# A change to a kernel

A Trainium2 kernel in Tile. Each change is traced through the code before it is run; then its result is given, and at the end why.

## The inputs

From the reference program:

~~~python
D_MODEL = 1024
BATCH = 1
SEQ = 128
DEPTH = 2
DEC_BATCH = 1
DEC_SEQ = 512
PAST_LEN = 256
GRID_W = 64
N_MIXERS = 2
N_NA_LAYERS = (DEPTH + 1) // 2
N_SSM_LAYERS = DEPTH // 2
NA_HEADS = 16
HEAD_DIM = D_MODEL // NA_HEADS
ATTN_SCALE = HEAD_DIM ** -0.5
WIN_R = 8
WIN_C = 16
Q_BLOCK_C = 16
KEY_BLOCK_C = 2 * WIN_C
ATTN_Q_BLOCK = 128
SSM_GROUP = 16
SSM_GROUPS = D_MODEL // SSM_GROUP
SSM_STATE = 64
N_DIR = 2
D_FF = -(-8 * D_MODEL // (3 * 256)) * 256
N_MOD = 6
EPS = 1e-6
kernel_name = "hybrid_natten_s5_diffusion_step"
~~~

The reference program's inputs, by name, type and shape:

~~~text
x_prompt: float32 [1, 128, 1024]
x_sample: float32 [1, 512, 1024]
cache_k: float32 [1, 1, 256, 16, 64]
cache_v: float32 [1, 1, 256, 16, 64]
state_ssm_re: float32 [1, 1, 2, 64, 64]
state_ssm_im: float32 [1, 1, 2, 64, 64]
c: float32 [1, 1024]
c_ctx: float32 [1024]
norm_mix: float32 [2, 1024]
norm_ffn: float32 [2, 1024]
ada_w: float32 [2, 1024, 6144]
ada_b: float32 [2, 6144]
na_w_qkv: float32 [1, 1024, 3072]
na_w_o: float32 [1, 1024, 1024]
na_q_gain: float32 [1, 64]
na_k_gain: float32 [1, 64]
na_rpb: float32 [1, 16, 15, 31]
ssm_lambda_re: float32 [1, 2, 64, 64]
ssm_lambda_im: float32 [1, 2, 64, 64]
ssm_log_step: float32 [1, 2, 64]
ssm_b_re: float32 [1, 2, 64, 64, 16]
ssm_b_im: float32 [1, 2, 64, 64, 16]
ssm_c_re: float32 [1, 2, 64, 16, 64]
ssm_c_im: float32 [1, 2, 64, 16, 64]
ssm_d: float32 [1, 1024]
ssm_w_glu: float32 [1, 1024, 2048]
ffn_w1: float32 [2, 1024, 2816]
ffn_w3: float32 [2, 1024, 2816]
ffn_w2: float32 [2, 2816, 1024]
~~~

## The kernel

This version passes the check below. Parts that the changes do not touch are left out, as marked.

~~~python
import math
from contextlib import ExitStack
import numpy as np
import concourse.bass as bass
import concourse.tile as tile
from concourse import mybir
from concourse.masks import make_identity
F32 = mybir.dt.float32
F32R = mybir.dt.float32r
BF16 = mybir.dt.bfloat16
F16 = mybir.dt.float16
I32 = mybir.dt.int32
AF = mybir.ActivationFunctionType
ALU = mybir.AluOpType
AX = mybir.AxisListType
PSUM = bass.MemoryType.PSUM
DRAM = bass.MemoryType.DRAM
P = 128
D = 1024
KT = D // P
NTOK = 640
HALF = 320
NCTX = 128
HEADS = 16
HD = 64
NPAIR = HEADS // 2
PAST = 256
DFF = 2816
FT = DFF // P
EPS = 1e-6
NEG = -1.0e30
GROUPS = 64
GC = 16
TC = 8
GT = P // GC
NST = 64
NCOL = 81
WROW = 82
NPW = 9
LC = 16
LL = 64
MAGIC = 12582912.0
INV2PI = 1.0 / (2.0 * math.pi)
PI_A = 6.28125
PI_B = float(np.float32(np.uint32(int(np.float32(2 * math.pi - 6.28125).view(np.uint32)) & 0xFFFFF000).view(np.float32)))
PI_C = float(np.float32(2 * math.pi - PI_A - PI_B))
# ... lines 47 to 49 left out
FF_CHUNKS = (8, 8, 6)
BW = 2 * 648 + 16
NP = 96
SH, SC, GA = 0, 1, 2
KEY0 = (0, 64, 192, 256)
VT = {-1: (0,), 0: (1, 2), 1: (5, 6), 2: (6, 7), 3: (3, 4)}
BTYPE = (0, 1, 1, 2)
def tail_order(n, tail=4):
    r = [(m, h) for m in range(n - tail) for h in range(2)]
    return r + [(m, h) for h in range(2) for m in range(n - tail, n)]
def head_order(n, head=2):
    return [(m, h) for h in range(2) for m in range(head)] + [(m, h) for m in range(head, n) for h in range(2)]
def psplit(ap):
    v = ap.rearrange("p (t j) -> p t j", j=LC + LL)
    return ((0, v[:, :, 0:LC]), (1, v[:, :, LC:]))
class Kernel:
    def __init__(self, tc, a, o, dbg=None, stop=None):
        self.tc, self.nc, self.a, self.o, self.dbg, self.stop = tc, tc.nc, a, o, dbg or {}, stop
    def load_w(self, src, nk):
        nc = self.nc
        raw = self.wraw.tile([P, KT, P], F32, tag="wraw", name="wraw")
        nc.sync.dma_start(raw[:, :nk, :], src)
        pool, tag = self.wsets[self.wi % len(self.wsets)]
        self.wi += 1
        wh = pool.tile([P, KT, P], F32R, tag="wh" + tag, name="wh")
        wl = pool.tile([P, KT, P], F32R, tag="wl" + tag, name="wl")
        nc.scalar.activation(wh[:, :nk, :], raw[:, :nk, :], AF.Copy)
        nc.vector.tensor_tensor(wl[:, :nk, :], raw[:, :nk, :], wh[:, :nk, :], op=ALU.subtract)
        return wh, wl
    def wpool(self, es, name, raw, sets):
        self.wraw = es.enter_context(self.tc.tile_pool(name=name + "r", bufs=raw, side="right", reuse_waits="tile"))
        p = es.enter_context(self.tc.tile_pool(name=name, bufs=1, side="right", reuse_waits="tile"))
        self.wsets = [(p, f"{name}{i}") for i in range(sets)]
        self.wi = 0
    def htiles(self, raw=False):
        tiles = [[self.hp.tile([P, 4 * 648], F32R, tag=tag, name=tag) for _ in range(2)] for tag in ("hh", "hl")]
        parts = [[t[k // 4][:, (k % 4) * 648 : (k % 4) * 648 + NTOK] for k in range(KT)] for t in tiles]
        return (parts, tiles) if raw else parts
    def btiles(self, n):
        parts = []
        for _ in range(2):
            t = [self.bp.tile([P, BW], F32R, tag="b", name="bt") for _ in range((n + 1) // 2)]
            parts.append([t[k // 2][:, (k % 2) * 648 : (k % 2) * 648 + NTOK] for k in range(n)])
        return parts
    def linear(self, ps, w, h, nk, c0, n):
        nc = self.nc
        i = 0
        for k in range(nk):
            for x, y in ((0, 0), (0, 1), (1, 0)):
                nc.tensor.matmul(ps, w[x][:, k, :], h[y][k][:, c0 : c0 + n], start=(i == 0), stop=(i == 3 * nk - 1))
                i += 1
    def rstd(self, pool, ms, n, dim, mult=None):
        nc = self.nc
        r0 = pool.tile([P, n], F32, tag="rs_a", name="rs_a", bufs=1)
        nc.scalar.activation(r0, ms, AF.Abs_reciprocal_sqrt, bias=self.eps, scale=1.0 / dim)
        t = pool.tile([P, n], F32, tag="rs_b", name="rs_b", bufs=1)
# ... lines 106 to 113 left out
    def ada(self, layer, which, fts):
        nc = self.nc
        for ft in fts:
            raw = self.adap.tile([P, D], F32, tag="adaw", name="adaw")
            nc.sync.dma_start(raw, self.a["ada"][layer, which * KT + ft])
            for cond in range(2):
                junk = self.adap.tile([P, D], BF16, tag="adaj", name="adaj", bufs=1)
                nc.vector.scalar_tensor_tensor(
                    junk, raw, 1.0, self.cs[:, cond, :], op0=ALU.mult, op1=ALU.mult,
                    accum_out=self.macc[:, layer, which, ft, cond : cond + 1],
                )
            b = self.adab[:, layer, which, ft : ft + 1]
            dst = self.mod[:, layer, which, ft, :]
            src = self.macc[:, layer, which, ft, :]
            if which in (1, 4):
                gn = self.normg[:, layer, which // 3, ft : ft + 1]
                nc.vector.tensor_scalar(dst, src, b, 1.0, op0=ALU.add, op1=ALU.add)
                nc.vector.tensor_scalar(dst, dst, gn, None, op0=ALU.mult)
            else:
                nc.vector.tensor_scalar(dst, src, b, None, op0=ALU.add)
    def modcol(self, layer, which, ft, cond):
        return self.mod[:, layer, which, ft, cond : cond + 1]
    def sumsq_add(self, acc, x, first):
        nc = self.nc
        if first:
            nc.scalar.activation(acc, x, AF.Square)
        else:
            s = self.npool.tile([P, HALF], F32, tag="xr", name="sq", bufs=4)
            nc.scalar.activation(s, x, AF.Square)
            nc.vector.tensor_tensor(acc, acc, s, op=ALU.add)
    def modulate(self, x, rs, layer, sub, k, segs):
        nc = self.nc
        t = self.npool.tile([P, HALF], F32, tag="xr", name="xr", bufs=4)
        nc.vector.tensor_tensor(t, x, rs, op=ALU.mult)
        for c, ti in segs(t):
            nc.vector.tensor_scalar(
                ti, ti, self.modcol(layer, 3 * sub + SC, k, c), self.modcol(layer, 3 * sub + SH, k, c),
                op0=ALU.mult, op1=ALU.add,
            )
        return t
    def split(self, hi, lo, x):
        self.nc.scalar.activation(hi, x, AF.Copy)
        self.nc.vector.tensor_tensor(lo, x, hi, op=ALU.subtract)
    def norm_ms(self, acc):
        ms = self.aux.tile([P, HALF], F32, tag="aux", name="ms")
        self.nc.tensor.matmul(ms, self.ones, acc, start=True, stop=True)
        return ms
    def norm_split(self, half, ms, xsrc, hh, hl, layer, sub, segs):
        c0 = half * HALF
        rs = self.rstd(self.npool, ms, HALF, float(D))
        for k in range(KT):
            h = self.modulate(xsrc(k, c0), rs, layer, sub, k, segs)
            self.split(hh[k][:, c0 : c0 + HALF], hl[k][:, c0 : c0 + HALF], h)
    def residual(self, x, m, c0, ps, gate_which, layer):
        nc = self.nc
        xs = x[:, m, c0 : c0 + HALF]
        for (c, xi), (_, pi) in zip(psplit(xs), psplit(ps)):
            nc.vector.scalar_tensor_tensor(xi, pi, self.modcol(layer, gate_which, m, c), xi, op0=ALU.mult, op1=ALU.add)
    def move(self, dst, src):
        self.nc.sync.dma_start(dst.bitcast(F32), src.bitcast(F32))
    def dump(self, name, ap):
        if name in self.dbg:
            self.nc.sync.dma_start(self.dbg[name], ap)
    def run(self):
        tc, nc, a = self.tc, self.nc, self.a
        with ExitStack() as es:
            pool = lambda name, bufs=1, **kw: es.enter_context(tc.tile_pool(name=name, bufs=bufs, **kw))
# ... lines 181 to 183 left out
            self.ident = cp.tile([P, P], F32, name="ident")
            make_identity(nc, self.ident)
            self.ones = cp.tile([P, P], F32, name="ones")
            nc.gpsimd.memset(self.ones, 1.0)
            self.eps = cp.tile([P, 1], F32, name="eps")
            nc.gpsimd.memset(self.eps, EPS)
            self.halfpi = cp.tile([P, 1], F32, name="halfpi")
            nc.gpsimd.memset(self.halfpi, math.pi / 2)
            x0 = self.xp.tile([P, KT, NTOK], F32, tag="x", name="x0")
            self.cs = cp.tile([P, 2, D], F32, name="cs")
            self.adab = cp.tile([P, 2, 6, KT], F32, name="adab")
            nc.sync.dma_start(self.adab, a["ada_b"])
            self.normg = cp.tile([P, 2, 2, KT], F32, name="normg")
            nc.sync.dma_start(self.normg, a["norms"])
            self.macc = cp.tile([P, 2, 6, KT, 2], F32, name="macc")
            self.mod = cp.tile([P, 2, 6, KT, 2], F32, name="mod")
            self.lt = cp.tile([P, 7, GROUPS], F32, name="lt")
            self.e16 = cp.tile([P, 2, GROUPS], F32, name="e16")
            with ExitStack() as l0:
                self.adap = l0.enter_context(tc.tile_pool(name="adap", bufs=2, side="right"))
                self.wpool(l0, "w0", 2, 4)
                ot = self.attention_layer(x0)
            with ExitStack() as l0:
                self.adap = l0.enter_context(tc.tile_pool(name="adapf", bufs=1, side="right", reuse_waits="tile"))
                self.wpool(l0, "wf", 2, 4)
                self.accp, self.bp = pool("accp", 2, reuse_waits="tile"), pool("bp", 8, reuse_waits="tile")
                self.npool = l0.enter_context(tc.tile_pool(name="npool", bufs=2, side="right", reuse_waits="tile"))
                self.sp = l0.enter_context(tc.tile_pool(name="sp", bufs=1, side="right", reuse_waits="tile"))
                with tc.tile_pool(name="mmo", bufs=7, space=PSUM) as self.mm:
# ... lines 213 to 221 left out
            with ExitStack() as l1:
                self.adap = l1.enter_context(tc.tile_pool(name="adap1", bufs=2))
                self.npool = l1.enter_context(tc.tile_pool(name="npool1", bufs=2))
                self.wpool(l1, "w1", 3, 5)
                with tc.tile_pool(name="mmg", bufs=7, space=PSUM) as self.mm:
# ... lines 227 to 232 left out
    def attention_layer(self, x0):
        tc, nc, a = self.tc, self.nc, self.a
        with ExitStack() as es:
            pool = lambda name, bufs=1, **kw: es.enter_context(tc.tile_pool(name=name, bufs=bufs, **kw))
# ... lines 237 to 241 left out
            self.gain = self.ap.tile([P, P], F32, name="gain", bufs=1)
            self.gcol = self.ap.tile([P, 2], F32, name="gcol", bufs=1)
            self.mhalf = self.ap.tile([P, 8], F32, name="mhalf", bufs=1)
# ... lines 245 to 249 left out
            self.jobs = iter(jobs)
            self.jw, self.jqk, self.jv = [], {}, {}
            self.start(x0)
            ot = self.xp.tile([P, NPAIR, NTOK], F32, tag="x", name="ot")
            self.job()
            for hp in range(NPAIR):
                self.attend(hp, ot)
                if hp < NPAIR - 1:
                    self.job()
                    if hp % 2:
                        self.job()
                if hp == 1:
                    self.ssm_lambda(self.ap)
                for wh in (GA, 4, 3):
                    self.ada(0, wh, (hp,))
            self.dump("ot", ot)
            return ot
    def start(self, x0):
        nc, a = self.nc, self.a
        h = self.h
        ct = self.ap.tile([P, KT, 2], F32, name="condt", bufs=1)
        nc.sync.dma_start(ct, a["cond_t"])
        cr = self.ap.tile([1, 2 * D], F32, tag="vp", name="condr", bufs=3)
# ... lines 273 to 279 left out
        for i in range(4):
            ps = self.psT.tile([P, 512], F32, tag="pt", name="csps")
            nc.tensor.matmul(ps, self.ones[0:1, :], cr[:, i * 512 : (i + 1) * 512], start=True, stop=True)
            nc.scalar.activation(self.cs.rearrange("p c d -> p (c d)")[:, i * 512 : (i + 1) * 512], ps, AF.Silu)
        ms = [self.psS.tile([P, 512], F32, tag="s", name="ms") for _ in range(2)]
        for k in range(KT):
            sq = self.ap.tile([P, 2, NTOK], F32, tag="qkl", name="sq0")[:, 0, :]
# ... lines 287 to 290 left out
        sh = [self.mm.tile([P, 512], F32, tag="mm", name="shps") for _ in range(2)]
        for k in range(KT):
            raw = self.ap.tile([P, D], F32, tag="vp", name="adas", bufs=3)
# ... lines 294 to 297 left out
        row = self.ap.tile([P, 2, 512], F32, tag="qkl", name="shrow")[:2]
        tp = self.psT.tile([P, 512], F32, tag="pt", name="shT")
# ... lines 300 to 307 left out
        rs = self.ap.tile([P, 2, NTOK], F32, tag="qkh", name="rs0")
# ... lines 309 to 318 left out
        (kind, i), w = self.jw.pop(0)
        self.jqk[0] = [self.ap.tile([P, 2, NTOK], F32R, tag=tag, name=tag) for tag in ("qkh", "qkl")]
        ps = [self.mm.tile([P, 512], F32, tag="mm", name="qkps") for _ in range(3)]
        ps += [self.psS.tile([P, 512], F32, tag="s", name="qkps") for _ in range(2)]
# ... lines 323 to 334 left out
        for t in range(5):
            self.qk_store(n.pop(0), t, 1, 0)
            if t < 3:
                n.append(self.qk_norm(ps[t + 2][:, :256], 1))
    def fetch(self):
        job = next(self.jobs, None)
        if job is None:
            return
        src = self.a["w_qk" if job[0] == "qk" else "w_v"][job[1]]
        w = [self.load_w(src[i], KT) for i in range(2)]
        v = lambda ap: ap.rearrange("p a b -> p (a b)").rearrange("p (k n) -> p k n", n=256)
        self.jw.append((job, [[v(w[i][part]) for i in range(2)] for part in range(2)]))
    def token_matmuls(self, ps, t, w, k):
        for i, (x, y) in enumerate(((0, 0), (0, 1), (1, 0))):
            self.nc.tensor.matmul(
                ps, self.h[x][k][:, t * P : (t + 1) * P], w[y][k // 4][:, k % 4, :],
                start=(k == 0 and i == 0), stop=(k == KT - 1 and i == 2),
            )
    def job(self):
        self.fetch()
        (kind, i), w = self.jw.pop(0)
        if kind == "qk":
            self.jqk[i] = [self.ap.tile([P, 2, NTOK], F32R, tag=tag, name=tag) for tag in ("qkh", "qkl")]
        else:
            for pr in range(2):
                self.jv[2 * i + pr] = self.ap.tile([P, 3, 10, P], BF16, tag="vp", name="vp", bufs=3)
        pend = None
        for t0, n in ((0, 2), (2, 2), (4, 1)):
            ps = self.mm.tile([P, 512], F32, tag="mm", name="qkps")
            for t in range(t0, t0 + n):
                for k in range(KT):
                    self.token_matmuls(ps[:, (t - t0) * 256 : (t - t0 + 1) * 256], t, w, k)
                if t == t0 + n - 1:
                    if kind == "qk":
                        y = self.qk_norm(ps[:, : n * 256], n)
                    else:
                        self.v_split(i, ps[:, : n * 256].rearrange("p (t h d) -> p t h d", h=2, d=P), t0, n)
            if kind == "qk":
                if pend:
                    self.qk_store(*pend)
                pend = (y, t0, n, i)
        if kind == "qk":
            self.qk_store(*pend)
        else:
            for pr in range(2):
                self.v_rest(2 * i + pr)
    def qk_norm(self, ps, n):
        nc = self.nc
        v = lambda ap: ap.rearrange("p (t d) -> p t d", d=HD)
        g = 4 * n
        w = g * HD
        sq = self.ap.tile([P, 512], F32, tag="nn", name="sqn", bufs=2)[:, :w]
        nc.scalar.activation(sq, ps, AF.Square)
        ss = self.ap.tile([P, 8], F32, tag="ss", name="ss", bufs=4)[:, :g]
        nc.vector.tensor_reduce(ss, v(sq), axis=AX.X, op=ALU.add)
        nc.gpsimd.tensor_scalar(ss, ss, 1.0 / HD, EPS, op0=ALU.mult, op1=ALU.add)
        nc.gpsimd.tensor_tensor(ss, ss, self.mhalf[:, :g], op=ALU.pow)
        y = self.ap.tile([P, 512], F32, tag="yn", name="yn", bufs=2)[:, :w]
        nc.vector.tensor_tensor(v(y), v(ps), ss.unsqueeze(2).broadcast_to([P, g, HD]), op=ALU.mult)
        return y
    def qk_store(self, y, t0, n, hp):
        nc = self.nc
        if t0 == 0:
            kn = self.ap.tile([P, P], F32, tag="kn", name="kn", bufs=1)
            nc.gpsimd.tensor_tensor(kn, y[:, P : 2 * P], self.gain, op=ALU.mult)
            nc.sync.dma_start(self.o["new_k"][:, hp * P : (hp + 1) * P], kn)
        tq = self.psT.tile([P, 512], F32, tag="pt", name="tq")
        for i in range(2):
            for t in range(n):
                nc.tensor.transpose(tq[:, (i * n + t) * P : (i * n + t + 1) * P], y[:, (2 * t + i) * P : (2 * t + i + 1) * P], self.ident)
        for i in range(2):
            hi, lo = (d[:, i, t0 * P : (t0 + n) * P] for d in self.jqk[hp])
            src, g = tq[:, i * n * P : (i + 1) * n * P], self.gcol[:, i : i + 1]
            nc.scalar.activation(hi, src, AF.Copy, scale=g)
            nc.vector.scalar_tensor_tensor(lo, src, g, hi, op0=ALU.mult, op1=ALU.subtract)
    def v_parts(self, dst, src):
        nc = self.nc
        rr = self.ap.tile([P, 2, P], F32, tag="rr", name="rr")[:, : src.shape[1], :]
        nc.scalar.activation(dst(0), src, AF.Copy)
        nc.vector.tensor_tensor(rr, src, dst(0), op=ALU.subtract)
        nc.scalar.activation(dst(1), rr, AF.Copy)
        nc.vector.tensor_tensor(dst(2), rr, dst(1), op=ALU.subtract)
    def v_split(self, c, ps, t0, n):
        nc = self.nc
        if t0 == 0:
            y = self.ap.tile([P, 2 * P], F32, tag="rr", name="vnew")
            nc.scalar.activation(y, ps[:, 0].rearrange("p h d -> p (h d)"), AF.Copy)
            nc.sync.dma_start(self.o["new_v"][:, c * 2 * P : (c + 1) * 2 * P], y)
        for pr in range(2):
            vp = self.jv[2 * c + pr]
            self.v_parts(lambda i: vp[:, i, t0 : t0 + n, :], ps[:, :, pr, :])
    def v_rest(self, hp):
        nc, vp = self.nc, self.jv[hp]
        nc.vector.tensor_copy(vp[:HD, :, 5:8, :], vp[HD:, :, 1:4, :])
        nc.vector.tensor_copy(vp[HD:, :, 5:8, :], vp[:HD, :, 2:5, :])
        cv = self.ap.tile([P, 2, P], F32, tag="ck", name="cv", bufs=1)
        nc.sync.dma_start(cv, self.a["cache_v"][hp])
        self.v_parts(lambda i: vp[:, i, 8:10, :], cv)
    def attend(self, hp, ot):
        nc, a = self.nc, self.a
        ck = self.ap.tile([P, PAST], F32, tag="ck", name="ck", bufs=1)
        nc.sync.dma_start(ck, a["cache_k"][hp])
        c = [self.ap.tile([P, PAST], F32R, tag=tag, name=tag) for tag in ("ch", "cl")]
        nc.scalar.activation(c[0], ck, AF.Copy, scale=-1.0)
        nc.vector.scalar_tensor_tensor(c[1], ck, -1.0, c[0], op0=ALU.mult, op1=ALU.subtract)
        bm = [None, None]
        for j in range(2):
            bm[j] = self.ap.tile([P, 3, PAST], F32, tag="bm", name="bm")
            nc.sync.dma_start(bm[j], a["bias"][2 * hp + j])
        for b in range(-1, 4):
            qc = NCTX * (b + 1)
            otok = self.ap.tile([P, P], F32, tag="otok", name="otok")
            po = self.aux.tile([P, 512], F32, tag="aux", name="po")
            for j in range(2):
                self.unit(hp, c, j, b, qc, bm[j], po, otok)
            pt = po[:, 256 : 256 + P]
            nc.tensor.transpose(pt, otok, self.ident)
            if b < 0:
                dst = ot[:, hp, :].rearrange("p (t j) -> p t j", t=TC)[:, :, 0:LC]
                src = pt.rearrange("p (j t) -> p t j", t=TC)
                nc.scalar.activation(dst, src, AF.Copy)
            else:
                for g in range(2):
                    dst = ot[:, hp, :].rearrange("p (c j) -> p c j", c=TC)[:, :, LC:].rearrange("p c (r g) -> p c r g", g=8)[:, :, :, 2 * b + g]
                    src = pt[:, g * 64 : (g + 1) * 64].rearrange("p (r c) -> p c r", c=8)
                    nc.scalar.activation(dst, src, AF.Copy)
    def unit(self, hp, c, j, b, qc, bm, po, otok):
        nc = self.nc
        rows = slice(j * HD, (j + 1) * HD)
        qk, vp = self.jqk[hp], self.jv[hp]
        s = self.psS.tile([P, 512], F32, tag="s", name="s")
        p = self.ap.tile([P, 512], F32, tag="p", name="p")
        sm = self.ap.tile([P, 8], F32, tag="sm", name="sm", bufs=4)
        three = ((0, 0), (0, 1), (1, 0))
        n, kc = (P, 0) if b < 0 else (PAST, NCTX + KEY0[b])
        for i, (x, y) in enumerate(three):
            nc.tensor.matmul(s[:, :n], qk[x][rows, 0, qc : qc + P], qk[y][rows, 1, kc : kc + n], start=(i == 0), stop=(i == 2))
        if b < 0:
            nc.vector.tensor_reduce(sm[:, 0:1], s[:, :n], axis=AX.X, op=ALU.max, negate=True)
            nc.scalar.activation(p[:, :n], s[:, :n], AF.Exp, bias=sm[:, 0:1], accum_out=sm[:, 1:2])
        else:
            n = 2 * PAST
            for i, (x, y) in enumerate(three):
                nc.tensor.matmul(s[:, PAST:], qk[x][rows, 0, qc : qc + P], c[y][rows, :], start=(i == 0), stop=(i == 2))
            nc.vector.tensor_reduce(sm[:, 3:4], s[:, PAST:], axis=AX.X, op=ALU.min)
            nc.vector.tensor_tensor_reduce(
                s[:, :PAST], s[:, :PAST], bm[:, BTYPE[b], :], -1.0, sm[:, 3:4], op0=ALU.add, op1=ALU.min, accum_out=sm[:, 0:1]
            )
            nc.scalar.activation(p, s, AF.Exp, bias=sm[:, 0:1], scale=-1.0, accum_out=sm[:, 1:2])
        nc.vector.reciprocal(sm[:, 2:3], sm[:, 1:2])
        pt = self.psT.tile([P, 512], F32, tag="pt", name="pt")
        nt = n // P
        for i in range(nt):
            nc.tensor.transpose(pt[:, i * P : (i + 1) * P], p[:, i * P : (i + 1) * P], self.ident)
        ph = self.ap.tile([P, 512], F16, tag="ph", name="ph")
        pl = self.ap.tile([P, 512], F16, tag="pl", name="pl")
        nc.scalar.activation(ph[:, :n], pt[:, :n], AF.Copy)
        nc.vector.tensor_tensor(pl[:, :n], pt[:, :n], ph[:, :n], op=ALU.subtract)
        vt = VT[b] + ((8, 9) if b >= 0 else ())
        o = po[:, j * HD : (j + 1) * HD]
        i = 0
        for t, v in enumerate(vt):
            for x, part in ((ph, 0), (ph, 1), (ph, 2), (pl, 0), (pl, 1)):
                nc.tensor.matmul(
                    o, x[:, t * P : (t + 1) * P], vp[:, part, v, j * HD : (j + 1) * HD],
                    start=(i == 0), stop=(i == 5 * nt - 1),
                )
                i += 1
        nc.scalar.activation(otok[:, j * HD : (j + 1) * HD], o, AF.Copy, scale=sm[:, 2:3])
    def attention_out(self, ot):
        nc, a = self.nc, self.a
        o = self.htiles()
        for k in range(KT):
            self.split(o[0][k], o[1][k], ot[:, k, :])
        x = self.xp.tile([P, KT, NTOK], F32, tag="x", name="x1")
        self.x = x
        for k in range(0, KT, 2):
            nc.sync.dma_start(x[:, k : k + 2, :], a["x_new"][:, k : k + 2, :])
        self.acc = [self.accp.tile([P, HALF], F32, tag="acc", name="acc") for _ in range(2)]
        w = {}
        for m, half in tail_order(KT):
            if m not in w:
                w[m] = self.load_w(a["w_o"][m], KT)
            c0 = half * HALF
            ps = self.mm.tile([P, HALF], F32, tag="mm", name="mmps")
            self.linear(ps, w[m], o, KT, c0, HALF)
            self.residual(x, m, c0, ps, GA, 0)
            self.sumsq_add(self.acc[half], x[:, m, c0 : c0 + HALF], m == 0)
        self.dump("x1", x)
    def ffn(self, layer):
        tc = self.tc
        with tc.tile_pool(name="mmf", bufs=6, space=PSUM) as self.mm, \
                tc.tile_pool(name="auxf", bufs=2, space=PSUM) as self.aux:
            self.ffn_body(layer)
    def ffn_body(self, layer):
        nc, a, x = self.nc, self.a, self.x
        h = self.btiles(KT)
        acc, self.acc = self.acc, [self.accp.tile([P, HALF], F32, tag="acc", name="acc") for _ in range(2 * (1 - layer))]
        for half in range(2):
# ... lines 534 to 538 left out
        for ci, nf in enumerate(FF_CHUNKS):
# ... lines 540 to 542 left out
            for f, half in head_order(nf, 2 if ci == 0 else 0):
# ... lines 544 to 546 left out
                p1 = self.mm.tile([P, HALF], F32, tag="mm", name="p1")
                p3 = self.mm.tile([P, HALF], F32, tag="mm", name="p3")
                self.linear(p1, w[f][0], h, KT, c0, HALF)
                self.linear(p3, w[f][1], h, KT, c0, HALF)
                s = self.npool.tile([P, HALF], F32, tag="xr", name="silu", bufs=4)
# ... lines 552 to 560 left out
            for m, half in tail_order(KT, 4 if last else 0):
# ... lines 562 to 564 left out
                ps = self.mm.tile([P, HALF], F32, tag="mm", name="p2")
# ... lines 566 to 575 left out
        for _ in self.bg:
            pass
    def cmul(self, e, outr, outi, ar, ai, br, bi, tmp, neg=False):
        e.tensor_tensor(outr, ar, br, op=ALU.mult)
        e.tensor_tensor(tmp, ai, bi, op=ALU.mult)
        e.tensor_tensor(outr, outr, tmp, op=ALU.subtract)
        e.tensor_tensor(outi, ar, bi, op=ALU.mult)
        e.tensor_tensor(tmp, ai, br, op=ALU.mult)
        e.tensor_tensor(outi, outi, tmp, op=ALU.add)
    def trig_arg(self, out, th, t):
        e = self.nc.vector
        e.tensor_scalar(t, th, INV2PI, MAGIC, op0=ALU.mult, op1=ALU.add)
        e.tensor_scalar(t, t, -MAGIC, None, op0=ALU.add)
        for i, c in enumerate((PI_A, PI_B, PI_C)):
            e.scalar_tensor_tensor(out, t, -c, out if i else th, op0=ALU.mult, op1=ALU.add)
        e.tensor_scalar(out, out, PI32, -PI32, op0=ALU.min, op1=ALU.max)
# ... lines 592 to 604 left out
    def ssm_lambda(self, pool):
        nc, e = self.nc, self.nc.vector
        lam = pool.tile([P, 12, GROUPS], F32, name="lam", bufs=1)
        nc.sync.dma_start(lam[:, 0:3], self.a["ssm_lam"])
        lre, lim, step, th, mag, t, r, r8, u = (lam[:, i] for i in range(9))
        ib = lam[:, 9].bitcast(I32)
        are, aim, fre, fim, m8, c8, s8 = (self.lt[:, i] for i in range(7))
        self.exp(step, step, t, r, ib)
        e.tensor_tensor(th, lim, step, op=ALU.mult)
        e.tensor_tensor(mag, lre, step, op=ALU.mult)
        e.tensor_scalar(u, mag, float(TC), None, op0=ALU.mult)
        self.exp(m8, u, t, r, ib)
        self.exp(mag, mag, t, r, ib)
        self.trig_arg(r, th, t)
        e.tensor_scalar(th, th, float(TC), None, op0=ALU.mult)
        self.trig_arg(r8, th, t)
        nc.scalar.activation(aim, r, AF.Sin)
        nc.scalar.activation(s8, r8, AF.Sin)
        nc.scalar.activation(t, r, AF.Abs)
        nc.scalar.activation(u, r8, AF.Abs)
        nc.scalar.activation(are, t, AF.Sin, bias=self.halfpi, scale=-1.0)
        nc.scalar.activation(c8, u, AF.Sin, bias=self.halfpi, scale=-1.0)
        e.tensor_tensor(are, are, mag, op=ALU.mult)
        e.tensor_tensor(aim, aim, mag, op=ALU.mult)
        v, w = lam[:, 10], lam[:, 11]
        e.tensor_tensor(v, lre, lre, op=ALU.mult)
        e.tensor_tensor(w, lim, lim, op=ALU.mult)
        e.tensor_tensor(v, v, w, op=ALU.add)
        e.reciprocal(v, v)
        e.tensor_scalar(u, are, -1.0, None, op0=ALU.add)
        e.tensor_tensor(fre, u, lre, op=ALU.mult)
        e.tensor_tensor(t, aim, lim, op=ALU.mult)
        e.tensor_tensor(fre, fre, t, op=ALU.add)
        e.tensor_tensor(fre, fre, v, op=ALU.mult)
        e.tensor_tensor(fim, aim, lre, op=ALU.mult)
        e.tensor_tensor(t, u, lim, op=ALU.mult)
        e.tensor_tensor(fim, fim, t, op=ALU.subtract)
        e.tensor_tensor(fim, fim, v, op=ALU.mult)
    def ssm_prep(self):
        nc, a = self.nc, self.a
        sp, e = self.sp, nc.vector
        G, L = GROUPS, 2 * NST
        are, aim, fre, fim, _, c8, s8 = (self.lt[:, i] for i in range(7))
        qd = self.dp.tile([2 * KT, TC, 2, 4, L], F32, name="qd")
        ch = sp.tile([P, 5, G], F32, tag="tmp", name="chain")
        t = ch[:, 4]
        v, n = (fre, fim), (ch[:, 0], ch[:, 1])
        for k in range(TC):
            ps = self.aux.tile([P, 512], F32, tag="aux", name="zT")
            for i in range(2):
                nc.tensor.transpose(ps[:G, i * L : (i + 1) * L], v[i], self.ident)
            z = sp.tile([G, 2, L], F32, tag="qb", name="zk")
# ... lines 657 to 665 left out
        pt = sp.tile([P, 2, NPW, G], F32, name="ptab")
        ch = sp.tile([P, 5, G], F32, tag="tmp", name="chain")
# ... lines 668 to 681 left out
        self.bbp = sp.tile([P, 2, GT // 2, 3, GC], F32, name="bbp")
        nc.gpsimd.memset(self.bbp.rearrange("p i g k c -> p (i g k c)"), 0.0)
        dcol = sp.tile([48, G], F32, name="dcol")
        nc.sync.dma_start(dcol[32:48], a["ssm_d"])
        yield
        self.bd = self.dp.tile([KT, P, 2, GT, L], F32, name="bd")
        self.cd = self.dp.tile([KT, 2, P, 2, GT // 2, P], F32, name="cd")
        self.md = self.dp.tile([KT, 2, P, GT // 2, P], F32, name="md")
        self.ed = self.dp.tile([KT, P, 2, GT, NCOL], F32, name="ed")
# ... lines 691 to 705 left out
    def rotations(self, g0, c8, s8):
        nc, sp = self.nc, self.sp
        et = sp.tile([P, 2, GT, LL + 1 + NCOL], F32, tag="A", name="etab")
# ... lines 709 to 714 left out
        while n < LL:
            tmp = sp.tile([P, GT, 32], F32, tag="etmp", name="etmp")[:, :, :n]
# ... lines 717 to 721 left out
    def store_rotations(self, ct, et):
        nc = self.nc
        g0 = ct * GT
        en, ex = et[:, :, :, : LL + 1], et[:, :, :, LL + 1 :]
        e = nc.gpsimd
        for i in range(2):
            e.tensor_copy(ex[:NST, i, :, 0 : LC + 1], en[:NST, i, :, 1 : LC + 2])
            e.tensor_copy(ex[:NST, i, :, LC + 1 :], en[:NST, i, :, 1:])
            e.tensor_copy(ex[NST:, i, :, 0 : LC + 1], en[NST:, i, :, LC::-1])
            e.tensor_copy(ex[NST:, i, :, LC + 1 :], en[NST:, i, :, LL:0:-1])
            e.tensor_copy(self.e16[:, i, g0 : g0 + GT], en[:, i, :, LC])
        e.dma_start(self.ed[ct].rearrange("p i g c -> p (i g) c"), ex.rearrange("p i g c -> p (i g) c"))
    def input_matrices(self, ct, h, qd):
        nc, a, sp = self.nc, self.a, self.sp
        n = 8 * NST
        qb = sp.tile([P, 2, 2, n], F32, tag="qb", name="qb")
        nc.sync.dma_start(qb[:, 0].rearrange("p i x -> p (i x)"), qd[2 * ct + h].rearrange("t i g l -> t (i g l)").unsqueeze(1).broadcast_to([TC, GC, 2 * n]))
        nc.sync.dma_start(qb[:, 1].rearrange("p i x -> p (i x)"), a["ssm_bc"][2 * ct + h].unsqueeze(0).broadcast_to([TC, GC, 2 * n]))
        o = sp.tile([P, 2, n], F32, tag="o", name="bout")
        tmp = sp.tile([P, n], F32, tag="tmp", name="btmp")
        self.cmul(nc.vector, o[:, 0, :], o[:, 1, :], qb[:, 0, 0, :], qb[:, 0, 1, :], qb[:, 1, 0, :], qb[:, 1, 1, :], tmp)
        nc.sync.dma_start(self.bd[ct, :, :, 4 * h : 4 * h + 4, :].rearrange("p i g l -> p i (g l)"), o)
    def chunk_outputs(self, ct, h, pt, fe):
# ... lines 745 to 747 left out
        cb = sp.tile([P, 2, 2, n, GC], F32, tag="cb", name="cb")
        nc.sync.dma_start(cb.rearrange("p a i g c -> p (a i g c)"), a["ssm_cb"][2 * ct + h])
        co = sp.tile([P, 2, n, NPW, GC], F32, tag="co", name="co")
        tmp = sp.tile([P, n, NPW, GC], F32, tag="tmp", name="ctmp")
# ... lines 752 to 761 left out
        tmp = sp.tile([P, n, GC], F32, tag="tmp", name="bbt")
# ... lines 763 to 768 left out
    def chunk_response(self, ct, h, c, dcol):
# ... lines 770 to 773 left out
        dm = sp.tile([48, n, GC], F32, tag="dm", name="dm")
# ... lines 775 to 778 left out
        td = self.dp.tile([GC, n, (2 * TC - 1) * GC], F32, tag="td", name="td", bufs=2)
        kk = sp.tile([48, n, NPW * GC], F32, tag="o", name="kk")
        for j in range(0, n, 2):
            ps = self.aux.tile([P, 512], F32, tag="aux", name="kkps")
# ... lines 783 to 797 left out
    def ssm_layer(self):
        tc, nc, a, x = self.tc, self.nc, self.a, self.x
        NW = GT * WROW
        NX = GT * NCOL
        with ExitStack() as es:
            pool = lambda name, bufs=1, **kw: es.enter_context(tc.tile_pool(name=name, bufs=bufs, **kw))
# ... lines 804 to 807 left out
            tiles = [[self.bp.tile([P, BW], F32, tag="b", name=name) for _ in range(KT // 2)] for name in ("u", "uu")]
# ... lines 809 to 813 left out
            for half in range(2):
# ... lines 815 to 817 left out
                for k in range(KT):
                    t = self.npool.tile([P, HALF], F32, tag="xr", name="xr", bufs=1)
# ... lines 820 to 830 left out
            s0 = rp.tile([P, 2, GROUPS], F32, name="s0")
            nc.sync.dma_start(s0, a["ssm_s0"])
            fin = rp.tile([P, 2, GROUPS], F32, name="fin")
            dmask = rp.tile([P, WROW], F32, name="dmask")
# ... lines 835 to 837 left out
            wt = [[rp.tile([P, NW + 1], F32, name=f"w{i}{j}") for j in range(2)] for i in range(2)]
            xt = [rp.tile([P, NX + 16], F32, name=f"x{i}") for i in range(2)]
# ... lines 840 to 843 left out
            dc = rp.tile([P, NW + 1], F32, name="dec")
            nc.gpsimd.memset(dc[:, NW:], 0.0)
            z, zt = self.htiles(True)
            for ct in range(KT):
                g0 = ct * GT
                bt = mp.tile([P, 2, GT, 2 * NST], F32, tag="bt", name="bt", bufs=2)
                nc.sync.dma_start(bt, self.bd[ct])
                et = mp.tile([P, 2, NX], F32, tag="et", name="et", bufs=2)
                nc.sync.dma_start(et, self.ed[ct].rearrange("p i g c -> p i (g c)"))
                cm = mp.tile([P, 2, 2, GT // 2, P], F32, tag="cm", name="cm")
                nc.sync.dma_start(cm.rearrange("p h i g j -> p h (i g j)"), self.cd[ct].rearrange("h p i g j -> p h (i g j)"))
                mt = mp.tile([P, GT, P], F32, tag="mt", name="mt")
# ... lines 856 to 861 left out
                for i in range(2):
                    s = psa.tile([P, 2, 512], F32, tag=f"s{i}", name="sps")
# ... lines 864 to 871 left out
                for i in range(2):
                    t1 = mp.tile([P, NX], F32, tag="t1", name="t1", bufs=2)
                    t2 = mp.tile([P, NX], F32, tag="t2", name="t2", bufs=2)
# ... lines 875 to 878 left out
                for i in range(2):
                    nc.scalar.activation(w[i][:NST, LC + 1 : NW : WROW], s0[:NST, i, g0 : g0 + GT], AF.Copy)
                    nc.scalar.activation(w[i][NST:, WROW : NW + 1 : WROW], s0[NST:, i, g0 : g0 + GT], AF.Copy)
                    v = mp.tile([P, NW + 1], F32, tag=f"v{i}", name="v")
# ... lines 883 to 887 left out
                for i in range(2):
                    t1 = mp.tile([P, NX], F32, tag="t1", name="t1", bufs=2)
# ... lines 890 to 893 left out
                y = psa.tile([P, 2, 512], F32, tag="y", name="y")
# ... lines 895 to 899 left out
                if ct % 2 == 0:
                    zg = mp.tile([P, GT, 2, LC + LL], F32, tag="zg", name="zg")
# ... lines 902 to 905 left out
                if ct % 2:
                    zc = mp.tile([P, TC, 2, LC + LL], F32, tag="zc", name="zc")
# ... lines 908 to 912 left out
            fo = mp.tile([P, 2, GROUPS], F32, tag="t1", name="fo", bufs=2)
            ft = mp.tile([P, GROUPS], F32, tag="t2", name="ft", bufs=2)
# ... lines 915 to 918 left out
    def glu(self, z):
        nc, a, x = self.nc, self.a, self.x
        self.acc = [self.accp.tile([P, HALF], F32, tag="acc", name="acc") for _ in range(2)]
        self.ada(1, GA, range(KT))
        w = {}
        for m, half in tail_order(KT, 2):
# ... lines 925 to 927 left out
            pv = self.mm.tile([P, HALF], F32, tag="mm", name="pv")
            pg = self.mm.tile([P, HALF], F32, tag="mm", name="pg")
            self.linear(pg, w[m][1], z, KT, c0, HALF)
            self.linear(pv, w[m][0], z, KT, c0, HALF)
            s = self.npool.tile([P, HALF], F32, tag="xr", name="sig", bufs=4)
# ... lines 933 to 939 left out
def perm_features():
    p = np.arange(D).reshape(KT, GT, GC)
    return np.ascontiguousarray(p.transpose(0, 2, 1)).reshape(-1)
def perm_layer0():
    s = np.arange(512).reshape(8, 8, 8).transpose(1, 0, 2).reshape(-1)
    return np.concatenate([np.arange(128), 128 + s])
def perm_layer1():
    p = np.arange(128).reshape(LC, TC)
    s = 128 + np.arange(512).reshape(LL, TC)
    return np.concatenate([p, s], 0).T.reshape(-1)
def bias_index():
    idx = np.full((3, 2, 8, 8, 4, 8, 8), 15 * 31, np.int64)
    for kind, blk in enumerate((0, 1, 3)):
        col0 = min(max(blk * 16 - 8, 0), 32)
        g2, r, c, kg, kr, kc = np.meshgrid(*[np.arange(n) for n in (2, 8, 8, 4, 8, 8)], indexing="ij")
        qcol = blk * 16 + g2 * 8 + c
        kcol = col0 + kg * 8 + kc
        rel = kcol - np.clip(qcol - 8, 0, 48)
        ok = (rel >= 0) & (rel < 16)
        dc = np.clip(kcol - qcol, -15, 15)
        idx[kind] = np.where(ok, (kr - r + 7) * 31 + dc + 15, 15 * 31)
    return idx.reshape(3, 128, 256).transpose(1, 0, 2)
def wtiles(w, n_in, n_out):
    return np.ascontiguousarray(w.reshape(n_in, P, n_out, P).transpose(2, 1, 0, 3))
def layout(i):
# ... lines 965 to 977 left out
    r["qkgain"] = np.stack([np.tile(i["na_q_gain"][0], 2), np.tile(i["na_k_gain"][0], 2)], 1)
    r["kgain"] = np.tile(i["na_k_gain"][0], 2)[None]
# ... lines 980 to 983 left out
    ck = i["cache_k"][0, 0].transpose(1, 2, 0)
# ... lines 985 to 1000 left out
    cl = np.stack([c.transpose(0, 1, 4, 2, 3), b.transpose(0, 1, 3, 2, 4)])
# ... lines 1002 to 1006 left out
OUTS = {
# ... lines 1008 to 1013 left out
def kernel(**inputs):
# ... lines 1015 to 1017 left out
    arrays, ins, outs = {}, {}, {}
    for name, v in layout({k: np.asarray(v) for k, v in inputs.items()}).items():
        arrays[f"in_{name}"] = v
        ins[name] = nc.dram_tensor(f"in_{name}", v.shape, mybir.dt.from_np(v.dtype), kind="ExternalInput").ap()
    for name, shape in OUTS.items():
        outs[name] = nc.dram_tensor(f"out_{name}", shape, F32, kind="ExternalOutput").ap()
# ... lines 1024 to 1035 left out
~~~

## The check

Each version is built for the chip and then run in the instruction-level simulator with its race detector on. The run must end, and the outputs must be finite and agree with the reference within bounds. A version can fail by a data race, a semaphore race, a deadlock, NaN or inf, wrong values, a read of memory that it has not written, or a refusal by the build. The simulator fills memory that was never written with NaN and refuses most reads of bytes that still belong to an earlier tile. Tile gives a tile its slot at its first write; tiles of one tag take their slots in the order in which the code first writes them, while other ready work may be reordered; a deadlock over slots is found when the kernel is built.

## Change 1, to the kernel above

~~~diff
--- before.py
+++ after.py
@@ -54,6 +54,7 @@
 KEY0 = (0, 64, 192, 256)
 VT = {-1: (0,), 0: (1, 2), 1: (5, 6), 2: (6, 7), 3: (3, 4)}
 BTYPE = (0, 1, 1, 2)
+FILL = (32, 5, 10, 4)
 def tail_order(n, tail=4):
     r = [(m, h) for m in range(n - tail) for h in range(2)]
     return r + [(m, h) for h in range(2) for m in range(n - tail, n)]
@@ -251,17 +252,35 @@
             self.jw, self.jqk, self.jv = [], {}, {}
             self.start(x0)
             ot = self.xp.tile([P, NPAIR, NTOK], F32, tag="x", name="ot")
-            self.job()
-            for hp in range(NPAIR):
-                self.attend(hp, ot)
-                if hp < NPAIR - 1:
-                    self.job()
-                    if hp % 2:
-                        self.job()
-                if hp == 1:
-                    self.ssm_lambda(self.ap)
-                for wh in (GA, 4, 3):
-                    self.ada(0, wh, (hp,))
+            fill = self.projections(len(jobs) - 1)
+            ada = iter([(wh, ft) for ft in range(KT) for wh in (GA, 4, 3)])
+            units = [(hp, b, j) for hp in range(NPAIR) for b in range(-1, 4) for j in range(2)]
+            n = len(units)
+            with tc.manual_schedule(engines={nc.tensor.engine}):
+                for _ in range(FILL[0]):
+                    next(fill, None)
+                st = {}
+                for i in range(-2, n + 1):
+                    if i + 2 < n:
+                        st[i + 2] = self.scores(*units[i + 2])
+                    if i > 0 and units[i - 1][2]:
+                        self.turn(st[i - 1], ot)
+                    cnt = FILL[1 + units[i][0] % 2] if 0 <= i < n else FILL[3]
+                    for _ in range(cnt // 2):
+                        next(fill, None)
+                    if 0 <= i + 1 < n:
+                        self.weigh(st[i + 1])
+                    for _ in range(cnt - cnt // 2):
+                        next(fill, None)
+                    if 0 <= i < n:
+                        self.values(st[i], st.get(i - 1))
+                    if i % 5 in (0, 2, 4) and i >= 0:
+                        w = next(ada, None)
+                        if w:
+                            with tc.issue_after(self.mark.ins):
+                                self.ada(0, w[0], (w[1],))
+                    if i == 20:
+                        self.ssm_lambda(self.ap)
             self.dump("ot", ot)
             return ot
     def start(self, x0):
@@ -350,34 +369,34 @@
                 ps, self.h[x][k][:, t * P : (t + 1) * P], w[y][k // 4][:, k % 4, :],
                 start=(k == 0 and i == 0), stop=(k == KT - 1 and i == 2),
             )
-    def job(self):
-        self.fetch()
-        (kind, i), w = self.jw.pop(0)
-        if kind == "qk":
-            self.jqk[i] = [self.ap.tile([P, 2, NTOK], F32R, tag=tag, name=tag) for tag in ("qkh", "qkl")]
-        else:
-            for pr in range(2):
-                self.jv[2 * i + pr] = self.ap.tile([P, 3, 10, P], BF16, tag="vp", name="vp", bufs=3)
-        pend = None
-        for t0, n in ((0, 2), (2, 2), (4, 1)):
-            ps = self.mm.tile([P, 512], F32, tag="mm", name="qkps")
-            for t in range(t0, t0 + n):
-                for k in range(KT):
-                    self.token_matmuls(ps[:, (t - t0) * 256 : (t - t0 + 1) * 256], t, w, k)
-                if t == t0 + n - 1:
-                    if kind == "qk":
-                        y = self.qk_norm(ps[:, : n * 256], n)
-                    else:
-                        self.v_split(i, ps[:, : n * 256].rearrange("p (t h d) -> p t h d", h=2, d=P), t0, n)
+    def projections(self, n):
+        late = []
+        for _ in range(n):
+            self.fetch()
+            (kind, i), w = self.jw.pop(0)
             if kind == "qk":
-                if pend:
-                    self.qk_store(*pend)
-                pend = (y, t0, n, i)
-        if kind == "qk":
-            self.qk_store(*pend)
-        else:
-            for pr in range(2):
-                self.v_rest(2 * i + pr)
+                self.jqk[i] = [self.ap.tile([P, 2, NTOK], F32R, tag=tag, name=tag) for tag in ("qkh", "qkl")]
+            else:
+                for pr in range(2):
+                    self.jv[2 * i + pr] = self.ap.tile([P, 3, 10, P], BF16, tag="vp", name="vp", bufs=3)
+            for t0, n in ((0, 2), (2, 2), (4, 1)):
+                ps = self.mm.tile([P, 512], F32, tag="mm", name="qkps")
+                for t in range(t0, t0 + n):
+                    for k in range(KT):
+                        self.token_matmuls(ps[:, (t - t0) * 256 : (t - t0 + 1) * 256], t, w, k)
+                        yield
+                if late:
+                    self.qk_store(*late.pop())
+                if kind == "qk":
+                    late.append((self.qk_norm(ps[:, : n * 256], n), t0, n, i))
+                else:
+                    self.v_split(i, ps[:, : n * 256].rearrange("p (t h d) -> p t h d", h=2, d=P), t0, n)
+            if kind == "v":
+                for pr in range(2):
+                    self.v_rest(2 * i + pr)
+        for _ in range(8):
+            yield
+        self.qk_store(*late.pop())
     def qk_norm(self, ps, n):
         nc = self.nc
         v = lambda ap: ap.rearrange("p (t d) -> p t d", d=HD)
@@ -430,77 +449,83 @@
         cv = self.ap.tile([P, 2, P], F32, tag="ck", name="cv", bufs=1)
         nc.sync.dma_start(cv, self.a["cache_v"][hp])
         self.v_parts(lambda i: vp[:, i, 8:10, :], cv)
-    def attend(self, hp, ot):
+    def scores(self, hp, b, j):
         nc, a = self.nc, self.a
-        ck = self.ap.tile([P, PAST], F32, tag="ck", name="ck", bufs=1)
-        nc.sync.dma_start(ck, a["cache_k"][hp])
-        c = [self.ap.tile([P, PAST], F32R, tag=tag, name=tag) for tag in ("ch", "cl")]
-        nc.scalar.activation(c[0], ck, AF.Copy, scale=-1.0)
-        nc.vector.scalar_tensor_tensor(c[1], ck, -1.0, c[0], op0=ALU.mult, op1=ALU.subtract)
-        bm = [None, None]
-        for j in range(2):
-            bm[j] = self.ap.tile([P, 3, PAST], F32, tag="bm", name="bm")
-            nc.sync.dma_start(bm[j], a["bias"][2 * hp + j])
-        for b in range(-1, 4):
-            qc = NCTX * (b + 1)
-            otok = self.ap.tile([P, P], F32, tag="otok", name="otok")
-            po = self.aux.tile([P, 512], F32, tag="aux", name="po")
-            for j in range(2):
-                self.unit(hp, c, j, b, qc, bm[j], po, otok)
-            pt = po[:, 256 : 256 + P]
-            nc.tensor.transpose(pt, otok, self.ident)
-            if b < 0:
-                dst = ot[:, hp, :].rearrange("p (t j) -> p t j", t=TC)[:, :, 0:LC]
-                src = pt.rearrange("p (j t) -> p t j", t=TC)
-                nc.scalar.activation(dst, src, AF.Copy)
-            else:
-                for g in range(2):
-                    dst = ot[:, hp, :].rearrange("p (c j) -> p c j", c=TC)[:, :, LC:].rearrange("p c (r g) -> p c r g", g=8)[:, :, :, 2 * b + g]
-                    src = pt[:, g * 64 : (g + 1) * 64].rearrange("p (r c) -> p c r", c=8)
-                    nc.scalar.activation(dst, src, AF.Copy)
-    def unit(self, hp, c, j, b, qc, bm, po, otok):
-        nc = self.nc
+        if b < 0 and j == 0:
+            ck = self.ap.tile([P, PAST], F32, tag="ck", name="ck", bufs=1)
+            nc.sync.dma_start(ck, a["cache_k"][hp])
+            c = [self.ap.tile([P, PAST], F32R, tag=tag, name=tag) for tag in ("ch", "cl")]
+            nc.scalar.activation(c[0], ck, AF.Copy, scale=-1.0)
+            nc.vector.scalar_tensor_tensor(c[1], ck, -1.0, c[0], op0=ALU.mult, op1=ALU.subtract)
+            bm = [self.ap.tile([P, 3, PAST], F32, tag="bm", name="bm") for _ in range(2)]
+            for i in range(2):
+                nc.sync.dma_start(bm[i], a["bias"][2 * hp + i])
+            self.pair = c, bm
+        c, bm = self.pair
         rows = slice(j * HD, (j + 1) * HD)
-        qk, vp = self.jqk[hp], self.jv[hp]
+        qk, qc = self.jqk[hp], NCTX * (b + 1)
         s = self.psS.tile([P, 512], F32, tag="s", name="s")
         p = self.ap.tile([P, 512], F32, tag="p", name="p")
         sm = self.ap.tile([P, 8], F32, tag="sm", name="sm", bufs=4)
         three = ((0, 0), (0, 1), (1, 0))
         n, kc = (P, 0) if b < 0 else (PAST, NCTX + KEY0[b])
+        if b >= 0:
+            for i, (x, y) in enumerate(three):
+                nc.tensor.matmul(s[:, PAST:], qk[x][rows, 0, qc : qc + P], c[y][rows, :], start=(i == 0), stop=(i == 2))
         for i, (x, y) in enumerate(three):
             nc.tensor.matmul(s[:, :n], qk[x][rows, 0, qc : qc + P], qk[y][rows, 1, kc : kc + n], start=(i == 0), stop=(i == 2))
         if b < 0:
-            nc.vector.tensor_reduce(sm[:, 0:1], s[:, :n], axis=AX.X, op=ALU.max, negate=True)
+            self.mark = nc.vector.tensor_reduce(sm[:, 0:1], s[:, :n], axis=AX.X, op=ALU.max, negate=True)
             nc.scalar.activation(p[:, :n], s[:, :n], AF.Exp, bias=sm[:, 0:1], accum_out=sm[:, 1:2])
         else:
             n = 2 * PAST
-            for i, (x, y) in enumerate(three):
-                nc.tensor.matmul(s[:, PAST:], qk[x][rows, 0, qc : qc + P], c[y][rows, :], start=(i == 0), stop=(i == 2))
-            nc.vector.tensor_reduce(sm[:, 3:4], s[:, PAST:], axis=AX.X, op=ALU.min)
+            self.mark = nc.vector.tensor_reduce(sm[:, 3:4], s[:, PAST:], axis=AX.X, op=ALU.min)
             nc.vector.tensor_tensor_reduce(
-                s[:, :PAST], s[:, :PAST], bm[:, BTYPE[b], :], -1.0, sm[:, 3:4], op0=ALU.add, op1=ALU.min, accum_out=sm[:, 0:1]
+                s[:, :PAST], s[:, :PAST], bm[j][:, BTYPE[b], :], -1.0, sm[:, 3:4], op0=ALU.add, op1=ALU.min, accum_out=sm[:, 0:1]
             )
             nc.scalar.activation(p, s, AF.Exp, bias=sm[:, 0:1], scale=-1.0, accum_out=sm[:, 1:2])
         nc.vector.reciprocal(sm[:, 2:3], sm[:, 1:2])
+        return {"hp": hp, "b": b, "j": j, "n": n, "p": p, "sm": sm}
+    def weigh(self, u):
+        nc, n, p = self.nc, u["n"], u["p"]
         pt = self.psT.tile([P, 512], F32, tag="pt", name="pt")
-        nt = n // P
-        for i in range(nt):
+        for i in range(n // P):
             nc.tensor.transpose(pt[:, i * P : (i + 1) * P], p[:, i * P : (i + 1) * P], self.ident)
-        ph = self.ap.tile([P, 512], F16, tag="ph", name="ph")
-        pl = self.ap.tile([P, 512], F16, tag="pl", name="pl")
+        u["w"] = ph, pl = [self.ap.tile([P, 512], F16, tag=tag, name=tag) for tag in ("ph", "pl")]
         nc.scalar.activation(ph[:, :n], pt[:, :n], AF.Copy)
         nc.vector.tensor_tensor(pl[:, :n], pt[:, :n], ph[:, :n], op=ALU.subtract)
+    def values(self, u, before):
+        nc, j, b, vp = self.nc, u["j"], u["b"], self.jv[u["hp"]]
+        if j == 0:
+            u["otok"] = self.ap.tile([P, P], F32, tag="otok", name="otok")
+            u["po"] = self.aux.tile([P, 512], F32, tag="aux", name="po")
+        else:
+            u["otok"], u["po"] = before["otok"], before["po"]
+        ph, pl = u["w"]
         vt = VT[b] + ((8, 9) if b >= 0 else ())
-        o = po[:, j * HD : (j + 1) * HD]
+        o = u["po"][:, j * HD : (j + 1) * HD]
         i = 0
         for t, v in enumerate(vt):
             for x, part in ((ph, 0), (ph, 1), (ph, 2), (pl, 0), (pl, 1)):
                 nc.tensor.matmul(
                     o, x[:, t * P : (t + 1) * P], vp[:, part, v, j * HD : (j + 1) * HD],
-                    start=(i == 0), stop=(i == 5 * nt - 1),
+                    start=(i == 0), stop=(i == 5 * len(vt) - 1),
                 )
                 i += 1
-        nc.scalar.activation(otok[:, j * HD : (j + 1) * HD], o, AF.Copy, scale=sm[:, 2:3])
+        nc.scalar.activation(u["otok"][:, j * HD : (j + 1) * HD], o, AF.Copy, scale=u["sm"][:, 2:3])
+    def turn(self, u, ot):
+        nc, hp, b = self.nc, u["hp"], u["b"]
+        pt = u["po"][:, 256 : 256 + P]
+        nc.tensor.transpose(pt, u["otok"], self.ident)
+        if b < 0:
+            dst = ot[:, hp, :].rearrange("p (t j) -> p t j", t=TC)[:, :, 0:LC]
+            src = pt.rearrange("p (j t) -> p t j", t=TC)
+            nc.scalar.activation(dst, src, AF.Copy)
+        else:
+            for g in range(2):
+                dst = ot[:, hp, :].rearrange("p (c j) -> p c j", c=TC)[:, :, LC:].rearrange("p c (r g) -> p c r g", g=8)[:, :, :, 2 * b + g]
+                src = pt[:, g * 64 : (g + 1) * 64].rearrange("p (r c) -> p c r", c=8)
+                nc.scalar.activation(dst, src, AF.Copy)
     def attention_out(self, ot):
         nc, a = self.nc, self.a
         o = self.htiles()
@@ -604,7 +629,7 @@
         e.scalar_tensor_tensor(out, t, 1.0, i.bitcast(F32), op0=ALU.add, op1=ALU.mult)
     def ssm_lambda(self, pool):
         nc, e = self.nc, self.nc.vector
-        lam = pool.tile([P, 12, GROUPS], F32, name="lam", bufs=1)
+        lam = pool.tile([P, 12, GROUPS], F32, tag="bm", name="lam")
         nc.sync.dma_start(lam[:, 0:3], self.a["ssm_lam"])
         lre, lim, step, th, mag, t, r, r8, u = (lam[:, i] for i in range(9))
         ib = lam[:, 9].bitcast(I32)
~~~

### Trace

1. The diff, in order.
 - `FILL = (32, 5, 10, 4)` is new.
 - The `job`/`attend` loop becomes one interleaved loop under `tc.manual_schedule(engines={nc.tensor.engine})`, with `projections` as a generator.
 - `job` becomes `projections`, which stores q/k one chunk late through `late`. It touches tags qkh, qkl, vp (3 slots), mm, pt, yn.
 - `attend`/`unit` become `scores` (s, p, sm, ch, cl, bm), `weigh` (pt, ph, pl), `values` (otok, aux) and `turn`.
 - `ada` goes under `issue_after`.
 - `lam` moves from its own buffer to tag "bm".

2. Job order. `attention_layer` is partly left out, so the `jobs` list is not printed. The old calls constrain it: start took qk0, then v0, qk1, then {qk2, v1}, qk3, {qk4, v2}, qk5, {qk6, v3}, qk7. That makes 11 jobs after start. Each gives 5 token tiles x 8 k = 40 yields, and 8 more follow at the end. First assumption: qk before v inside each brace.

3. Running count of `next(fill)` at the start of trip i. Before the loop 32; i=-2 and -1 add 4 each, so 40 at i=0. Even hp adds 5 per unit and odd hp adds 10. Hence 90 at i=10, 190 at 20, 240 at 30, 340 at 40, 390 at 50. Code after yield m runs at next m+1.

4. Is q/k written before `scores` reads it? Pair 1 starts at i=8 (count 80). qk1 chunk 0 (tokens 0..255) is stored at next 73, chunk 2 at 81, chunk 4 at 97. b=-1 reads tokens 0..127 at count 80. b=0 reads keys 128..383 at i=10, count 90. b=1 reads up to 447 at i=12, count 110, and b=2 up to 575 later. Each store precedes its read. Pair 2 starts at i=18 with count 170; qk2 is complete at 137. v0 has its `v_rest` at next 41, and `values(0)` comes after 45. No unwritten read here.

5. PSUM within a unit. The score halves swap order: the cache half uses `start` first, then the left half uses `start` in the same bank. Each three-matmul group is complete before the next group's start. The PSUM page says the start clears bits, not data, so the finished half stands. `po` holds j=0 in columns 0..63, complete before j=1 starts, and the transpose goes to 256..383. This holds.

6. `turn(st[i-1])` for odd units precedes `values(i)`, which takes the next aux tile. One aux slot suffices, because the transposed result is read by ScalarE with no further PE work needed. `st[i-1]["otok"]` is set in the previous trip. `5 * len(vt)` equals the former `5 * nt` (1 or 4 tiles).

7. `lam` has 12*64*4 = 3072 bytes, exactly the 3*256*4 of bm. At i=20 pair 2's two bm tiles are already traced. With two slots lam waits until `scores(28)` at i=26 frees bm[0]; pair 3 takes bm at i=28, after lam's traced work. Nothing on PE needs lam in between. `self.mark` is a DVE instruction before the ada work it orders, so that edge points forward.

8. Slots of qkh/qkl. The default buffer count of `self.ap` is not printed. The old bm pair, both live, implies at least 2. A third buffer would add 2*5120 bytes for q/k alone, plus one more of every other default tag, beside h (40960), weights (40960), vp (23040) and x (20480). Moving lam into bm also points to tight space. Taking 2: qk(n) needs qk(n-2) released by its last `scores`.

9. Test each reuse by its first store.
 - qk2: next 113, i=12; qk0's last scores is at i=7.
 - qk3: next 193, i=20; qk1's last at i=17.
 - qk4: next 233, i=28; qk2's last at i=27.
 - qk5: next 313, i=37; `scores(39)` stands just before it in the same trip.
 - qk6: yields 321..360, chunk 0 stored at next 353, which is i=42. qk4's last reader, `scores(49)`, is issued only at i=47. The surplus (150 steps per two pairs against 120 needed) has run ahead.

10. Does an early store merely wait, or does it hold PE? `qk_store` transposes into a `psT` tile, `tq`, then `nc.scalar.activation(hi, src, ...)` and the DVE subtract write the q/k slots. Those two cannot run until qk4 is released, so `tq` stays held. PE continues with one pt slot fewer. At i=44, next 361 issues the store of qk6 chunk 2, whose transposes take a second pt slot and hold it for the same reason. Then `self.weigh(st[45])` needs a third.

11. How many pt slots exist? PSUM has 8 banks. start takes three mm tiles and two psS tiles as one list of five accumulators, and aux needs one. If all five are live together, as the list suggests, that leaves psT at most 2. So `weigh(45)` has no slot; it stands in fixed PE order before `scores(47..49)`, the only work that frees qk4. The cycle is: weigh(45) -> tq drain -> qk4 release -> scores(49) -> PE order behind weigh(45). Reordering on ScalarE or VectorE cannot help.

12. The vp slots under the same job order: jv7 needs jv4, last read at i=49, while its first write is at next 377, i=47. Only two v3 mm tiles are held by then (count 390), so with three mm slots PE reaches `values(49)`. This one closes.

13. The other order, v before qk in a brace: v3 has yields 321..360 and its first write is at next 337. jv7 again waits for jv4 until i=49. Three mm tiles are held by next 360, and next 361 at i=44 needs a fourth. PE stops before `values(49)`, so this order also locks.

14. Weighing. Data order, PSUM groups and the lam tile hold. The projection fill outruns the attention units around pair 4, and fixed PE order turns the slot wait into a cycle in both job orders. The remaining doubt is the unprinted buffer counts: three q/k slots or a deeper psT would loosen it. The forecast is a slot deadlock found at build.

Verdict before the run: it deadlocks (chance of passing: 24 in 100).

### Result

The version deadlocked.

~~~text
DeadlockException: Deadlock detected!
Tile x1_6307 (needed by I-6308, InstDMACopy from kernel.py::537) is waiting for a slot of tag 'x' of pool 'xp' (bufs=1); all of that tag's slots are held by ot_568.
Tile hh_6287 (needed by I-6291, InstActivation from kernel.py::156) is waiting for a slot of tag 'hh' (without tag= or offset=, a tile's tag is its name) of pool 'hp' (bufs=2); all of that tag's slots are held by hh_115, hh_116.
Tile bm_4665 (needed by I-4667, InstDMACopy from kernel.py::462) is waiting for a slot of tag 'bm' (without tag= or offset=, a tile's tag is its name) of pool 'ap' (bufs=2); all of that tag's slots are held by bm_3936, bm_3937.
Tile cv_4884 (needed by I-4885, InstDMACopy from kernel.py::450) is waiting for a slot of tag 'ck' of pool 'ap' (bufs=1); all of that tag's slots are held by cv_4875.
Tile qkh_3981 (needed by I-4261, InstActivation from kernel.py::427) is waiting for a slot of tag 'qkh' (without tag= or offset=, a tile's tag is its name) of pool 'ap' (bufs=2); all of that tag's slots are held by qkh_2642, qkh_3589.
Tile pt_4418 (needed by I-4419, InstMatmult from kernel.py::493) is waiting for a slot of tag 'pt' (without tag= or offset=, a tile's tag is its name) of pool 'psT' (bufs=2); all of that tag's slots are held by tq_4256, tq_4380.
Tile wraw_6442 (needed by I-6443, InstDMACopy from kernel.py::72) is waiting for a slot of tag 'wraw' (without tag= or offset=, a tile's tag is its name) of pool 'wfr' (bufs=2); all of that tag's slots are held by wraw_6314, wraw_6376.
If the tiles on a line above must be live at the same time, raise bufs= for their tag or give some of them another tag.
  line 1049, in kernel: with tile.TileContext(nc, schedule_with_timeline_sim=True) as tc:
~~~

## Trying a fix

Steps 9 to 11 found it: qkh_3981 is qk6 behind qkh_2642 (qk4) and qkh_3589 (qk5); tq_4256 and tq_4380 hold psT, blocking pt_4418 of weigh(45). The surplus sits in FILL, so a repair has to match 120 steps per two pairs yet meet every first read.

~~~diff
--- before.py
+++ after.py
@@ -55,5 +55,5 @@
 VT = {-1: (0,), 0: (1, 2), 1: (5, 6), 2: (6, 7), 3: (3, 4)}
 BTYPE = (0, 1, 1, 2)
-FILL = (32, 5, 10, 4)
+FILL = (36, 4, 8, 4)
 def tail_order(n, tail=4):
     r = [(m, h) for m in range(n - tail) for h in range(2)]
~~~

Counts become 44, 84, 164, 204, 284, 324, 404 and 444 at successive pairs. qk6 is first stored at next 353 in trip 53, after scores(49) in trip 47; v3 starts at 377 in trip 56, after values(49). The risk is lateness: qk1, qk3, qk5 and qk7 beat their first read by only three steps, 76 against 73 for qk1. Likely job order and buffer counts fit the message; a hidden later fault remains possible. Chance of passing: 80 in 100.

The patched version passed the check.

The run confirms that spacing the projection steps removes the cycle; it gives no chip result, since the patched version was not run there. The patch cures the fault. It gives up fill per unit: 4 and 8 steps instead of 5 and 10, with 36 instead of 32 before the loop. "v3 starts at 377 in trip 56" is loose: under the assumed order v3's matmuls start at step 361 in trip 54, and 377 is its first write to `vp`. "has to match 120 steps per two pairs" is too strong: a small surplus that ends before a freed slot is needed would also do. The job order remains an assumption.

## Why change 1 failed

The rule, from the slot assignment and the PE order fixed by `manual_schedule`: a store may wait for a slot only if the slot's last reader can still be issued while the store's PSUM tile is held. Before the change, each `self.job()` was written after the `attend` that last read the slots its q/k tiles reuse, and PE order was not fixed, so no such cycle arose. The patch restores that spacing at 120 steps per two pairs.

On a chip. The build stops while the instructions are being ordered, so no program exists and nothing reaches a chip.

The trace in hindsight. Steps 9 to 11 decided it, with the true cause: steps 353 and 361, trips 42 and 44, `weigh(45)`. Recounted, all agree.

Step 8 is false in two sums. "h (40960)": `htiles` makes four tiles of 4 x 648 x 4 = 10368 bytes, 41472. "vp (23040)": the tag also holds `condr`, [1, 2048] F32, 8192 bytes, and slots take the largest, so 24576. Neither carries the finding.

Guesses: two q/k slots (step 8) and two pt slots (step 11); the message confirms both. The unprinted job order was assumed qk first. The ids bm_3936 and qkh_3981, close together as at i=38, fit that, so step 13's branch likely did not occur. Step 12's three mm slots stay unconfirmed.

To carry over. When a generator that produces tiles is interleaved with the work that reads them under a fixed PE order, compare the steps it is given over one period of the loop with the steps that this period's readers need. Then follow the drift until a store needs a slot whose last reader is written later, and count the PSUM tiles held meanwhile. When slowing the generator, recount each first read too.
